# A change to a kernel

A Trainium2 kernel in raw Bass. Each change is traced through the code before it is run; then its result is given, and at the end why.

## The inputs

From the reference program:

~~~python
D_MODEL = 1024
BATCH = 1
SEQ = 256
DEPTH = 2
HEAD_DIM = 64
ATTN_Q_HEADS = 8
ATTN_KV_HEADS = 2
ATTN_GROUP = ATTN_Q_HEADS // ATTN_KV_HEADS
ATTN_WIDTH = ATTN_Q_HEADS * HEAD_DIM
ATTN_KV_WIDTH = ATTN_KV_HEADS * HEAD_DIM
WINDOW = 128
ATTN_BLOCK = 128
RWKV_HEADS = 8
RWKV_WIDTH = RWKV_HEADS * HEAD_DIM
DECAY_LORA = 64
ICLR_LORA = 64
GATE_LORA = 128
RWKV_SIZES = (RWKV_WIDTH, RWKV_WIDTH, RWKV_WIDTH, DECAY_LORA, ICLR_LORA, GATE_LORA)
RWKV_COLS = sum(RWKV_SIZES)
RWKV_LN_EPS = 64e-5
RET_HEADS = 8
RET_WIDTH = RET_HEADS * HEAD_DIM
RET_CHUNK = 128
ROPE_BASE = 10000.0
N_BRANCH = 3
IN_SIZES = (ATTN_WIDTH, ATTN_KV_WIDTH, ATTN_KV_WIDTH, RWKV_COLS,
            RET_WIDTH, RET_WIDTH, RET_WIDTH, RET_WIDTH, N_BRANCH * D_MODEL)
IN_WIDTH = sum(IN_SIZES)
D_FF = -((-8 * D_MODEL) // (3 * 256)) * 256
NORM_EPS = 1e-6
DEPTH_2 = 1
MIX_WIDTH = D_MODEL
MLSTM_WIDTH = MIX_WIDTH // 2
MLSTM_HEADS = 4
MLSTM_HEAD_DIM = MLSTM_WIDTH // MLSTM_HEADS
MLSTM_CHUNK = 128
def setup_inputs(seed=0):
    out = dict(first_inputs(seed))
    for name, value in second_inputs(seed + 1).items():
        if name != "x":
            out[name + "_2"] = value
    return out
def setup_inputs(seed=0):
    import zlib
    import numpy as np
    out = dict(_drawn_inputs(seed))
    spreads = {}
    factors = {'attn_q_norm_g': 8.0,
     'attn_k_norm_g': 8.0,
     'attn_sinks': 29.424,
     'rwkv_w2': 8.0,
     'rwkv_k_k': 7.343,
     'rwkv_k_a': 4.51,
     'rwkv_lnx_g': 4.644,
     'rwkv_lnx_b': 4.991,
     'b_ada_2': 2.696,
     'g_mix_2': 5.49,
     'conv_qk_b_2': 34.292,
     'mlstm_norm_g_2': 8.0,
     'conv_hy_b_2': 3.012,
     'hy_freq_2': 5.851,
     'hyena_norm_g_2': 8.0,
     'g_ffn_2': 5.645,
     'g_final_2': 8.007}
    for name, (base, spread) in spreads.items():
        noise = np.random.default_rng([zlib.crc32(name.encode()), seed]).standard_normal(out[name].shape)
        drawn = base * np.exp(spread * noise) if base else spread * noise
        out[name] = jnp.asarray(drawn.astype(out[name].dtype))
    for name, factor in factors.items():
        out[name] = (out[name] * factor).astype(out[name].dtype)
    return out
~~~

## The kernel

This version passes the check below. Parts that the changes do not touch are left out, as marked.

~~~python
import math
from contextlib import ExitStack
import numpy as np
import concourse.bass as bass
import concourse.mybir as mybir
from concourse.alu_op_type import AluOpType as ALU
F32 = mybir.dt.float32
U32 = mybir.dt.uint32
F32R = mybir.dt.float32r
ACT = mybir.ActivationFunctionType
AX = mybir.AxisListType.X
P = 128
T = 256
TT = T // P
D = 1024
KD = D // P
LAYERS = 2
# ... lines 18 to 75 left out
C_N = C_HALF + 2
PL_G1, PL_G2, PL_QN, PL_KN, PL_MU, PL_W0, PL_A0, PL_KK, PL_KA, PL_RK, PL_LG, PL_LB, PL_SINK = (
    0, 8, 16, 17, 18, 32, 36, 40, 44, 48, 52, 56, 60)
PL_N = PL_SINK + 16
# ... lines 80 to 164 left out
def build(nc, io):
    ctx = ExitStack()
    with ctx:
# ... lines 168 to 174 left out
        def sem(name):
            return ctx.enter_context(nc.semaphore(name))
        ring = sb("ring", [P, RING, SLOT])
        xT = sb("xT", [P, KD, T])
        hT = sb("hT", [P, KD, T])
        con = sb("con", [P, C_N])
        par = sb("par", [P, PL_N])
        lora = sb("lora", [P, 1024])
# ... lines 183 to 215 left out
        ident, ones, bd = con[:, C_ID:C_ID + P], con[:, C_ONES:C_ONES + P], con[:, C_BD:C_BD + P]
        perm = con[:, C_PERM:C_PERM + P]
# ... lines 218 to 240 left out
        SILU = proj[:, 24:28, :].rearrange("p a b -> p (a b)").rearrange("p (a b) -> p a b", b=512)
        high_0 = rounded("high_0", "work", 512, [SLOT])
        XU_H, XU_L = rounded("xu_h", "tri", 0, [KD, T]), rounded("xu_l", "tri", KD * T, [KD, T])
        high_a, high_f = rounded("high_a", "proj", 28 * T, [2, SLOT]), rounded("high_f", "work", 8192, [2, SLOT])
        ring_low = rounded("ring_low", "ring", 0, [RING, SLOT])
        XH_A, XL_A = rounded("xh_a", "work", 9216, [KD, T]), rounded("xl_a", "work", 11264, [KD, T])
        XH_F, hT_low = rounded("xh_f", "work", 3072, [KD, T]), rounded("hT_low", "hT", 0, [KD, T])
        HID_H, HID_low = rounded("hid_h", "proj", 28 * T, [FB, T]), rounded("hid_low", "proj", 0, [FB, T])
        def width(n):
            return FB * P if n >= S_DOWN else SLOT
        def high(n):
            if n == 0:
                return high_0
            tile, first = (high_a, 0) if n < S_OUT else (high_f, S_OUT)
            return tile[:, (n - first) % 2, :]
        mod_rows = w_(15360, 512)
        MOD2 = mod[:, :].rearrange("p (l b n) -> p l n b", l=LAYERS, n=4)
# ... lines 258 to 263 stand in the diff
        sq_ready, ss_ready, std_ready, h_ready = sem("sq_ready"), sem("ss_ready"), sem("std_ready"), sem("h_ready")
        act_taken, dve_taken, silu_ready = sem("act_taken"), sem("dve_taken"), sem("silu_ready")
        high_ready, low_dve, low_pool, vec_order = sem("high_ready"), sem("low_dve"), sem("low_pool"), sem("vec_order")
        names = """z_ready lora_in lora_done lora_out kk_sq kk_ss kk_std cum_ready exps_ready gram_in bonus_in bonus_ss
            bonus_out tok_ready tok_out gm_zero pool_made gram_ready gram_taken l_ready l_taken lm_zero q1_zero q1_ready tq_ready q0_ready qt_ready w1_ready w1_masked dq_ready
            rhs_ready rhs_out u_ready u_out y_ready y_out s_ready st_ready ln_in ln_ss ln_std ob_ready
            att_sq att_ss att_std att_qk att_tr att_kv sc_ready sc_max sc_exp p_ready pt_ready pt_out oa_ready oa_out
            rot_ready rot_out vr_ready vr_out dec_loaded rs_ready rs_out oc_psum oc_out oc_sq oc_ss oc_std oc_ready""".split()
        L = {n: sem(n) for n in names}
        (z_ready, lora_in, lora_done, lora_out, kk_sq, kk_ss, kk_std, cum_ready, exps_ready, gram_in, bonus_in, bonus_ss,
         bonus_out, tok_ready, tok_out, gm_zero, pool_made, gram_ready, gram_taken, l_ready, l_taken, lm_zero, q1_zero, q1_ready, tq_ready, q0_ready, qt_ready, w1_ready, w1_masked, dq_ready,
         rhs_ready, rhs_out, u_ready, u_out, y_ready, y_out, s_ready, st_ready, ln_in, ln_ss, ln_std, ob_ready,
         att_sq, att_ss, att_std, att_qk, att_tr, att_kv, sc_ready, sc_max, sc_exp, p_ready, pt_ready, pt_out, oa_ready, oa_out,
         rot_ready, rot_out, vr_ready, vr_out, dec_loaded, rs_ready, rs_out, oc_psum, oc_out, oc_sq, oc_ss, oc_std, oc_ready) = (L[n] for n in names)
        layer_sems = range(z_ready.num, oc_ready.num + 1)
        assert sorted(s.num for s in L.values()) == list(layer_sems)
        def done(l, q):
# ... lines 281 to 290 left out
        def hrow(h):
            return slice(HD * (h % 2), HD * (h % 2) + HD)
# ... lines 293 to 296 left out
        wrt = lora[:, 256:384].rearrange("p (k e) -> p k e", e=EXPERTS)
        hyw1, hyw2 = lora[0:33, 384:448], lora[0:64, 448:512]
        ARG, TRN = lora[0:64, 512:768], lora[0:64, 768:1024]
# ... lines 300 to 347 left out
        S = {n: again[i - 1] if 0 < i <= len(again) else sem(n) for i, n in enumerate(names2)}
# ... lines 349 to 355 left out
        BASE2 = START + LAYERS * LAYER_BLOCKS
        FULL2 = 32 * LAYERS * LAYER_SLOTS // RING
# ... lines 358 to 360 left out
        def second_sync(sp, load, by_rows):
            for n in range(TWO_SLOTS):
                if n < RING:
                    sp.wait_ge(block_done, BASE2 - (RING - 1 - n))
                else:
                    m = n - RING + 1
                    sp.wait_ge(block_done, BASE2 + (2 * m if m <= 8 else 16 + m - 8))
                s = n % RING
                if n < 8:
                    at, cols = IN2_ORDER[n]
                    by_rows(io["w_in_2"][0][:, at:at + cols], s, cols)
                else:
                    by_rows(io["w_out_2"][0][:, 256 * (n - 8):256 * (n - 7)], s, 256)
            sp.wait_ge(block_done, BASE2 + TWO_BLOCKS)
            with sp.Fori(0, EXPERTS) as e:
                for n in range(EXPERT_SLOTS):
                    sp.wait_ge(expert_slots, EXPERT_SLOTS * e + EXPERT_SLOTS + n - RING_E + 1)
                    sp.sem_inc(slot_freed, 1)
                    if n < 8:
                        w = io[("w_gate_2", "w_up_2")[n // 4]][0][e]
                        rows, cols = 2 * P, F_E
                        w = w[rows * (n % 4):rows * (n % 4 + 1), :]
                    else:
                        cols = D
                        w = io["w_down_2"][0][e][4 * P * (n - 8):4 * P * (n - 7), :]
                    by_rows(w, n % RING_E, cols, expert_slot(n))
            sp.wait_ge(h2_ready, 3)
            sp.dma_start(io["yT"].rearrange("(k p) t -> p k t", p=P), hT[:, :, :]).then_inc(out_done, 16)
            sp.wait_ge(out_done, 16)
        def second_pool(pool):
            pool.wait_ge(layer_go, LAYERS)
        def second_tensor(pe):
            nt = nc.tensor
            def norm_sums(n):
                for k in range(KD):
                    if k % 2 == 0:
                        pe.wait_ge(sq2, 4 * (n - 1) + k // 2 + 1)
                    mm = nt.matmul(PS[:, 2, 0:T], ones, SQ2[:, k, :], start=(k == 0), stop=(k == KD - 1))
                mm.then_inc(ss2, 1)
# ... lines 400 to 403 left out
            def product(q, weight, moving, kn, n_blocks=2, m=P, hyena_at=None):
# ... lines 405 to 409 left out
                for b in range(n_blocks):
                    for k in range(kn):
                        if b == 0 and k == hyena_at:
                            pe.wait_ge(cat_ready, 2)
                        mm = nt.matmul(PS[0:m, q % 2, T * b:T * (b + 1)], weight(b, k), moving(k), start=(k == 0), stop=(k == kn - 1))
# ... lines 415 to 560 left out
            def experts():
# ... lines 562 to 565 left out
                for b in YB:
                    nt.matmul(PS[:, b, :], ZERO, con[:, 0:512], start=True, stop=False, skip_group_check=True)
                pe.sem_inc(scattered, 1)
                with pe.Fori(0, EXPERTS) as e:
# ... lines 570 to 595 left out
                    for b in range(KD):
                        o = slice(64 * (b // 4), 64 * (b // 4) + 64)
                        mm = nt.matmul(PS[:, YB[b // 2], T * (b % 2):T * (b % 2 + 1)], YE[o, P * (b % 4):P * (b % 4 + 1)], GE[o, :],
                                       start=False, stop=False, skip_group_check=True)
                    mm.then_inc(scattered, 1)
            norm_sums(1)
            project_beside_filters()
            mlstm()
            hyena()
            out()
            pe.sem_inc(expert_slots, EXPERT_SLOTS)
            norm_sums(2)
            route()
            experts()
            norm_sums(3)
        def second_scalar(act):
            na = nc.scalar
            def root(n):
                act.wait_ge(ss2, n)
                na.activation(STD2, PS[:, 2, 0:T], ACT.Sqrt, bias=epsc, scale=1.0 / D).then_inc(std2, 1)
# ... lines 616 to 622 stand in the diff
            act.dma_start(hyw2, io["hy_w2_2"][0]).then_inc(two_loaded, 16)
            act.dma_start(HYW3[0:64, :], io["hy_w3_2"][0]).then_inc(two_loaded, 16)
            act.dma_start(DELTA, io["hy_deltas_2"].partition_broadcast(P).rearrange("p o n -> p (o n)")).then_inc(two_loaded, 16)
            def proj_out(lo, hi):
                for q in range(lo, hi):
                    act.wait_ge(block_done, BASE2 + q + 1)
                    at = IN2_BLOCKS[q // 2]
                    for b in range(2):
                        if at is None:
                            n = 2 * (q % 2) + b
                            ins = na.activation(G4[0:H2, n, :], PS[0:H2, q % 2, T * b:T * (b + 1)], ACT.Identity,
                                                bias=p2[0:H2, P2_BG + n:P2_BG + n + 1])
                        else:
                            n = at + 2 * (q % 2) + b
                            ins = na.activation(proj[:, n, :], PS[:, q % 2, T * b:T * (b + 1)], ACT.Sigmoid if at == 12 else ACT.Identity,
                                                bias=p2[:, P2_BIN + n:P2_BIN + n + 1])
                    ins.then_inc(act2, 1)
# ... lines 640 to 651 left out
            for n in range(2):
                proj_out(n, n + 1)
                act.wait_ge(f_arg, n + 1)
                na.activation(ARG, ARG, ACT.Sin).then_inc(f_sin, 1)
            proj_out(2, 3)
            act.wait_ge(f_abs, 1)
            for n in range(4):
                filter_windows(2 * n, 2 * n + 2)
                proj_out(3 + n, 4 + n)
            filter_spectra(0, 4)
            proj_out(7, 8)
# ... lines 663 to 672 left out
            proj_out(8, 9)
# ... lines 674 to 677 left out
            for h in range(H2):
# ... lines 679 to 682 left out
                proj_out(9 + 2 * h, min(11 + 2 * h, 16))
# ... lines 684 to 708 left out
        def second_vector(dve):
# ... lines 710 to 715 left out
            def square(n):
                x = slice(2 * n, 2 * n + 2)
                nv.tensor_tensor(SQ2[:, x, :], xT[:, x, :], xT[:, x, :], ALU.mult).then_inc(sq2, 1)
# ... lines 719 to 721 left out
            def norm(n, gain, shift):
                root(n)
                for k in range(KD):
                    ins = nv.scalar_tensor_tensor(hT[:, k, :], xT[:, k, :], gain[:, k:k + 1], RSTD2, ALU.mult, ALU.mult)
# ... lines 726 to 854 left out
            def residual(n, signal, gate, bank):
                for b in range(2):
                    k = 2 * n + b
                    ins = nv.scalar_tensor_tensor(xT[:, k, :], PS[:, bank, T * b:T * (b + 1)], mod[:, gate + k:gate + k + 1], xT[:, k, :],
                                                  ALU.mult, ALU.add)
                ins.then_inc(signal, 1)
            def low_tokens(lo, hi):
                for i in range(lo, hi):
                    t, c = i // 2, slice(512 * (i % 2), 512 * (i % 2) + 512)
# ... lines 864 to 935 left out
                residual(n, moe_sum, 40, b)
                dve.wait_ge(moe_sum, n + 1)
                square(n)
            root(3)
            for k in range(KD):
                ins = nv.scalar_tensor_tensor(hT[:, k, :], xT[:, k, :], p2[:, P2_GFIN + k:P2_GFIN + k + 1], RSTD2, ALU.mult, ALU.mult)
            ins.then_inc(h2_ready, 1)
        block = ctx.enter_context(nc.Block())
        @block.sync
        def _(sp):
            def load(slot, pieces):
                for dst, src in pieces:
                    sp.dma_start(dst, src).then_inc(ring_full[slot], 16)
            def by_rows(w, slot, cols, place=None):
                place = ring[:, slot, :] if place is None else place
                n = w.shape[0] // P
                c = w.shape[1]
# ... lines 953 to 959 stand in the diff
                        sp.wait_ge(block_done, START + LAYER_BLOCKS * l + SLOT_DONE[n - RING])
                    else:
                        sp.wait_ge(block_done, START + LAYER_BLOCKS * l - (RING - 1 - n))
                    sp.sem_inc(slot_freed, 1)
                    s = n % RING
                    if n in S_ADA:
                        by_rows(io["w_ada_2"][0].rearrange("d (l n) -> l d n", l=LAYERS)[l][:, 512 * S_ADA.index(n):512 * S_ADA.index(n) + 512], s, 512)
                    elif n < N_PROJ // 2:
                        by_rows(io["w_in"][l][:, IN_ORDER[n]:IN_ORDER[n] + 512], s, 512)
                    elif n < S_OUT:
                        by_rows(io[("w_attn_o", "w_rwkv_o", "w_ret_o")[S_MIX.index(n)]][l], s, D)
                    elif n < S_FFN:
                        by_rows(io["w_out"][l][:, 512 * (n - S_OUT):512 * (n - S_OUT + 1)], s, 512)
                    elif n < S_DOWN:
                        c = 256 * (n - S_FFN)
                        load(s, [(ring[:, s, 2048 * g:2048 * (g + 1)].rearrange("p (k n) -> p k n", n=256),
                                  io[("w_ffn_gate", "w_ffn_up")[g]][l][:, c:c + 256].rearrange("(k p) n -> p k n", p=P))
                                 for g in range(2)])
                    else:
                        c = P * (n - S_DOWN)
                        by_rows(io["w_ffn_down"][l][:, c:c + P], s, P)
            second_sync(sp, load, by_rows)
        @block.gpsimd
        def _(pool):
            pool.memset(bias[:, 0:1], EPS).then_inc(bias_set, 1)
            pool.memset(bias[:, 1:2], LNX_EPS).then_inc(bias_set, 1)
            pool.memset(bias[:, 2:3], 1.0).then_inc(bias_set, 1)
            def low_parts(l, lo, hi):
                for j in range(lo, hi):
                    n = SPLIT[j]
                    c = slice(width(n) // 2, width(n))
                    w = ring[:, n % RING, c]
# ... lines 992 to 998 stand in the diff
                pool.memset(LM, 0.0).then_inc(lm_zero, 1)
                low_parts(l, 3, 5)
                pool.memset(Q1, 0.0).then_inc(q1_zero, 1)
                low_parts(l, 5, SPLIT_A)
                pool.wait_ge(oa_out, 3)
                pool.memset(w_(9216, 3072), 0.0).then_inc(gm_zero, 1)
                cos = con[:, C_COS:C_COS + T].unsqueeze(1).broadcast_to([P, HB, T])
                for n, at in enumerate((B_RQ, B_RK)):
                    x = proj[:, at:at + HB, :]
                    pool.wait_ge(rot_ready, n + 1)
                    pool.tensor_tensor(x, x, cos, ALU.mult).then_inc(pool_made, 1)
                pool.wait_ge(oc_out, 1)
                pool.tensor_tensor(GATED, proj[:, B_RQ:B_RQ + HB, :], proj[:, B_RG:B_RG + HB, :], ALU.mult).then_inc(pool_made, 1)
                low_parts(l, SPLIT_A, SPLIT_A + 2)
                pool.wait_ge(layer_fin, 3 * (l + 1))
                pool.sem_clear(layer_sems)
                pool.sem_inc(layer_go, 1)
                low_parts(l, SPLIT_A + 2, len(SPLIT))
            second_pool(pool)
        @block.tensor
        def _(pe):
# ... lines 1020 to 1032 left out
                                   start=(k < 4), stop=(k >= 4))
                mm.then_inc(block_done, 1)
            def ada_columns(l):
                taken(l, Q_COLS)
                pe.wait_ge(dve_taken, taken_at(l, Q_ADA[-1]))
                for b in range(4):
                    mm = nt.matmul(PS[:, bank(l, Q_COLS), N_ADA * b:N_ADA * (b + 1)], mod_rows[:, P * b:P * (b + 1)], con[:, C_SEL:C_SEL + N_ADA],
                                   start=True, stop=True)
                mm.then_inc(block_done, 1)
            def product(l, q, weight, moving, kn, n_blocks=2):
                taken(l, q)
                for b in range(n_blocks):
                    for k in range(kn):
                        mm = nt.matmul(PS[:, bank(l, q), T * b:T * (b + 1)], weight(b, k), moving(k), start=(k == 0), stop=(k == kn - 1))
                mm.then_inc(block_done, 1)
            def first_product(l, i, q, n, weight):
                j = SPLIT.index(n)
                m = 2 * l + i
# ... lines 1051 to 1057 stand in the diff
                        if b == 0:
                            pe.wait_ge(xu_high, KD * m + k + 1)
# ... lines 1060 to 1076 stand in the diff
                pe.wait_ge(low_dve, len(SPLIT) * l + j + 1)
                pe.wait_ge(low_pool, len(SPLIT) * l + j + 1)
                taken(l, q)
                h, w = high(n), ring_low[:, n % RING, :]
                for b in range(n_blocks):
                    out = PS[:, bank(l, q), T * b:T * (b + 1)]
                    for k in range(kn):
                        c = weight(b, k)
                        nt.matmul(out, h[:, c:c + P], high_x[:, k, :], start=(k == 0), stop=False)
                        nt.matmul(out, w[:, c:c + P], high_x[:, k, :], start=False, stop=False)
                    if b == 0 and low_at is not None:
                        pe.wait_ge(h_ready, low_at)
                    for k in range(kn):
                        c = weight(b, k)
                        mm = nt.matmul(out, h[:, c:c + P], low_x[:, k, :], start=False, stop=(k == kn - 1))
                mm.then_inc(block_done, 1)
            def norm_sums(m, lo, hi):
                for k in range(lo, hi):
                    if k % 2 == 0:
                        pe.wait_ge(sq_ready, 4 * m + k // 2 + 1)
                    mm = nt.matmul(PS[:, 2, 0:T], ones, SQ[:, k, :], start=(k == 0), stop=(k == KD - 1))
                if hi == KD:
                    mm.then_inc(ss_ready, 1)
# ... lines 1100 to 1106 left out
            def split_project(l, lo, hi):
                for q in range(lo, hi):
# ... lines 1109 to 1111 left out
                    elif q == 1:
                        split_product(l, q, 0, w, XU_H, XU_L, KD)
# ... lines 1114 to 1121 left out
            def lora_products():
                pe.wait_ge(lora_in, 2)
                for b in range(HB):
                    mm = nt.matmul(PS[:, 2 + b // 2, T * (b % 2):T * (b % 2 + 1)], lora[0:64, P * b:P * (b + 1)],
                                   proj[0:64, B_LORA, :], start=True, stop=True)
                mm.then_inc(lora_done, 1)
                for b in range(HB):
                    mm = nt.matmul(PS[:, 4 + b // 2, T * (b % 2):T * (b % 2 + 1)], lora[64:128, P * b:P * (b + 1)],
                                   proj[64:128, B_LORA, :], start=True, stop=True)
                mm.then_inc(lora_done, 1)
                for b in range(HB):
                    mm = nt.matmul(PS[:, 6 + b // 2, T * (b % 2):T * (b % 2 + 1)], lora[:, 512 + P * b:512 + P * (b + 1)],
# ... lines 1134 to 1172 left out
            def rwkv_grams(t):
                cols = slice(P * t, P * (t + 1))
# ... lines 1175 to 1249 left out
            def attention(l):
# ... lines 1251 to 1261 left out
                for kv in range(2):
                    mm = nt.matmul(PS[:, 5, T * kv:T * (kv + 1)], con[:, C_DUP + P * kv:C_DUP + P * (kv + 1)], proj[:, B_AK, :],
# ... lines 1264 to 1335 left out
                pe.wait_ge(h_ready, 6 * l + 3)
                for n in range(2):
                    for i in range(2):
                        split_product(l, Q_OUT + 2 * n + i, S_OUT + n, lambda b, k: 512 * k + P * (2 * i + b), XH_F, hT_low, KD)
            def ffn(l):
                for n in range(N_FFN // 2):
                    for g in range(2):
                        q, w = Q_FFN + 2 * n + g, lambda b, k: 2048 * g + 256 * k + P * b
                        if n + g == 0:
                            first_product(l, 1, q, S_FFN, w)
                        elif n == 0:
                            split_product(l, q, S_FFN, w, XU_H, XU_L, KD)
                        else:
                            if n == 1 and g == 0:
                                pe.wait_ge(h_ready, 6 * l + 4)
                            split_product(l, q, S_FFN + n, w, XH_F, hT_low, KD, low_at=6 * l + 5 if n == 1 and g == 0 else None)
                pe.wait_ge(h_ready, 6 * l + 6)
# ... lines 1353 to 1363 stand in the diff
                split_project(l, 12, 2 * SPLIT_A)
                project(l, 2 * SPLIT_A, 18)
                rwkv_decayed()
                rwkv_triangles(0)
                project(l, 18, 19)
                rwkv_triangles(1)
                project(l, 19, 20)
                attention(l)
                project(l, 29, 30)
                rwkv_blocks_transposed(0)
                rwkv_grams(0)
                rwkv_blocks_transposed(1)
                rwkv_levels(l)
                rwkv_chunk(l, 0)
                rwkv_chunk(l, 1)
                rwkv_norm_and_retention(l)
                mix(l, 2, 0, 4)
                pe.sem_inc(layer_fin, 1)
                out(l)
                ffn(l)
            pe.wait_ge(dve_taken, taken_at(LAYERS - 1, LAYER_BLOCKS - 1))
            pe.wait_ge(layer_go, LAYERS)
            second_tensor(pe)
        @block.scalar
        def _(act):
            na = nc.scalar
            def proj_out(l, lo, hi):
                for q in range(lo, hi):
                    act.wait_ge(block_done, done(l, q))
                    f = ACT.Copy
                    if 2 * q >= B_GATE:
                        f = ACT.Sigmoid
                    elif 2 * q >= B_RG:
                        f = ACT.Silu
                    na.activation(proj[:, 2 * q:2 * q + 2, :].rearrange("p a b -> p (a b)"), PS[:, bank(l, q), :], f).then_inc(act_taken, 1)
            def high_weights(l, *slots):
                for n in slots:
                    act.wait_ge(ring_full[n % RING], full(l, n))
                    if n in (1, 2):
                        act.wait_ge(block_done, done(l, -1))
                    elif n - 2 in SPLIT:
                        act.wait_ge(block_done, done(l, SLOT_DONE[n - 2] - 1))
                    w = slice(0, width(n))
                    na.activation(high(n)[:, w], ring[:, n % RING, w], ACT.Copy).then_inc(high_ready, 1)
# ... lines 1408 to 1414 left out
            def lora_outputs():
                for n, (dst, col) in enumerate(((X1, PL_W0), (AT, PL_A0))):
                    act.wait_ge(lora_done, n + 1)
                    for b in range(HB):
                        na.activation(dst[:, b, :], PS[:, 2 + 2 * n + b // 2, T * (b % 2):T * (b % 2 + 1)], ACT.Sigmoid,
                                      bias=par[:, col + b:col + b + 1]).then_inc(lora_out, 1)
# ... lines 1421 to 1453 left out
            def rwkv_norm():
                act.wait_ge(y_ready, 2)
                act.dma_start(w_(9216, HEADS * 3 * P), io["decay"]).then_inc(dec_loaded, 16)
                act.wait_ge(ln_ss, 2)
                na.activation(X2[:, :, :].rearrange("p a b -> p (a b)"), banks(6, 2), ACT.Sqrt, bias=lnxc, scale=1.0 / HD).then_inc(ln_std, 1)
            def attention(l):
# ... lines 1460 to 1464 left out
                proj_out(l, 20, 22)
                act.wait_ge(att_tr, 2)
                na.activation(KDUP[:, :, :].rearrange("p a b -> p (a b)"), PS[:, 5, :], ACT.Copy).then_inc(att_kv, 1)
                for r, (t, heads) in enumerate(ROUNDS):
# ... lines 1469 to 1471 left out
                    proj_out(l, *BESIDE_SOFTMAX[r])
                    act.wait_ge(pt_ready, r + 1)
                    na.activation(PT[:, :, :].rearrange("p a b -> p (a b)"), banks(6, 2), ACT.Copy).then_inc(pt_out, 1)
                    proj_out(l, *BESIDE_COPY[r])
# ... lines 1476 to 1481 left out
                for t in range(TT):
                    na.activation(VRET[:, t, :], PS[:, 6 + t, :], ACT.Copy).then_inc(vr_out, 1)
                act.wait_ge(oc_psum, 1)
                na.activation(proj[:, B_RQ:B_RQ + HB, :].rearrange("p a b -> p (a b)"), banks(6, 2), ACT.Copy).then_inc(oc_out, 1)
                act.wait_ge(oc_ss, 1)
                na.activation(XR[:, :, :].rearrange("p a b -> p (a b)"), banks(2, 2), ACT.Sqrt, bias=epsc, scale=1.0 / HD).then_inc(oc_std, 1)
            def ffn(l):
                for n in range(N_FFN // 2):
                    if n == 0:
                        act.wait_ge(dve_taken, taken_at(l, Q_FFN))
                        na.activation(SILU[:, 0, :], SILU[:, 0, :], ACT.Silu).then_inc(silu_ready, 1)
                    else:
                        act.wait_ge(block_done, done(l, Q_FFN + 2 * n))
                        if n >= 2:
                            act.wait_ge(dve_taken, taken_at(l, Q_FFN + 2 * n - 3))
                        na.activation(SILU[:, n % 2, :], PS[:, bank(l, Q_FFN), :], ACT.Silu).then_inc(act_taken, 1)
                    high_weights(l, S_FFN + 2 + n)
# ... lines 1499 to 1525 stand in the diff
                proj_out(l, 9, 10)
                high_weights(l, 6)
                proj_out(l, 10, 11)
                lora_outputs()
                proj_out(l, 11, 12)
                rwkv_prep()
                high_weights(l, 7)
                proj_out(l, 12, 14)
                rwkv_exponentials()
                proj_out(l, 14, 18)
                rwkv_decayed()
                proj_out(l, 18, 20)
                attention(l)
                proj_out(l, 29, 30)
                rwkv_blocks_transposed(0)
                rwkv_blocks_transposed(1)
                rwkv_chunk(0)
                rwkv_chunk(1)
                rwkv_norm()
                retention()
                act.wait_ge(block_done, done(l, Q_MIX[1][-1]))
                act.wait_ge(oc_ready, 1)
                act.sem_inc(layer_fin, 1)
                high_weights(l, S_OUT, S_OUT + 1, S_FFN, S_FFN + 1)
                norm_root(2 * l + 1)
                ffn(l)
                if l + 1 < LAYERS:
                    high_weights(l + 1, 0)
            act.wait_ge(dve_taken, taken_at(LAYERS - 1, LAYER_BLOCKS - 1))
            act.wait_ge(layer_go, LAYERS)
            second_scalar(act)
        @block.vector
        def _(dve):
            nv = nc.vector
            count = [0]
            def link(ins):
                count[0] += 1
# ... lines 1563 to 1569 stand in the diff
            def high_part(h, x):
                return nv.tensor_copy(h, x)
            def low_part(low, x, h):
                return nv.tensor_tensor(low, x, h.bitcast(F32), ALU.subtract)
            def square(n):
                x = slice(2 * n, 2 * n + 2)
                nv.tensor_tensor(SQ[:, x, :], xT[:, x, :], xT[:, x, :], ALU.mult).then_inc(sq_ready, 1)
            def unscaled_high(k, gain):
                nv.tensor_scalar(XU_H[:, k, :], xT[:, k, :], par[:, gain + k:gain + k + 1], None, ALU.mult).then_inc(xu_high, 1)
            def unscaled_low(m, k, gain):
                dve.wait_ge(xu_high, KD * m + k + 1)
                nv.scalar_tensor_tensor(XU_L[:, k, :], xT[:, k, :], par[:, gain + k:gain + k + 1], XU_H[:, k, :].bitcast(F32),
                                        ALU.mult, ALU.subtract).then_inc(xu_low, 1)
            def norm_scale(m):
                dve.wait_ge(std_ready, m + 1)
                nv.reciprocal(RSTD, STD).then_inc(rstd_ready, 1)
                dve.wait_ge(rstd_ready, m + 1)
            rstd_wide = RSTD.unsqueeze(1).broadcast_to([P, 2, T])
            def norm(gain, high_x, low_x, ready):
                for k in range(KD):
                    ins = nv.scalar_tensor_tensor(hT[:, k, :], xT[:, k, :], par[:, gain + k:gain + k + 1], RSTD, ALU.mult, ALU.mult)
# ... lines 1591 to 1597 left out
            def rwkv_mix(l):
# ... lines 1599 to 1603 left out
                for b in range(RW_BLOCKS):
                    ins = nv.scalar_tensor_tensor(raw[:, b, :], SHIFT[:, b, :], par[:, PL_MU + b:PL_MU + b + 1], raw[:, b, :],
# ... lines 1606 to 1608 left out
            def rwkv_prep(l):
                dve.wait_ge(z_ready, 1)
                for b in range(HB):
                    ins = nv.tensor_scalar(KK[:, b, :], k[:, b, :], par[:, PL_KK + b:PL_KK + b + 1], None, ALU.mult)
                link(ins)
                nv.tensor_tensor(X3, KK, KK, ALU.mult).then_inc(kk_sq, 1)
                low_weights(l, 6)
                dve.wait_ge(lora_out, 8)
                for b in range(HB):
                    for t in range(TT):
                        c = slice(P * t, P * (t + 1))
# ... lines 1620 to 1628 left out
                low_weights(l, 7)
# ... lines 1630 to 1633 left out
                for b in range(HB):
                    ins = nv.tensor_scalar(Y[:, b, :], AT[:, b, :], -1.0, par[:, PL_KA + b:PL_KA + b + 1], ALU.add, ALU.mult)
# ... lines 1636 to 1645 left out
                for b in range(HB):
                    ins = nv.scalar_tensor_tensor(Y[:, b, :], r[:, b, :], par[:, PL_RK + b:PL_RK + b + 1], k[:, b, :], ALU.mult, ALU.mult)
                ins.then_inc(bonus_in, 1)
            def rwkv_triangles(t):
                mask = con[:, C_GRAM:C_GRAM + P].bitcast(U32).unsqueeze(1).broadcast_to([P, 4, P])
# ... lines 1651 to 1654 left out
            def diagonal_blocks():
                dve.wait_ge(l_taken, GROUPS)
                for n in range(P // BLOCK):
                    c = slice(BLOCK * n, BLOCK * (n + 1))
# ... lines 1659 to 1661 left out
                for n in range(2):
                    ins = nv.tensor_copy(XB.rearrange("p i c -> p (i c)")[:, BLOCK // 2 * n:BLOCK // 2 * n + (BLOCK + 1) * (BLOCK // 2 - 1) + 1:BLOCK + 1],
                                         con[:, C_HALF + n:C_HALF + n + 1].broadcast_to([P, BLOCK // 2]))
# ... lines 1665 to 1673 left out
            def solved_blocks():
                dve.wait_ge(q1_zero, 1)
                for n in range(P // BLOCK):
                    c = slice(BLOCK * n, BLOCK * (n + 1))
                    ins = nv.transpose(Q1[c, :, c].rearrange("p u (c h) -> p c h u", h=2), XB[c, :, :].rearrange("p i c -> p c i"))
                ins.then_inc(q1_ready, 1)
            def rwkv_grams(t):
# ... lines 1681 to 1684 left out
                mask = con[:, C_GRAM + P:C_GRAM + 4 * P].bitcast(U32)
# ... lines 1686 to 1700 left out
            def rwkv_levels(l):
                for lev in range(BASE_LEVEL, LEVELS):
                    at = C_LVL + P * (lev - BASE_LEVEL)
                    lm = con[:, at:at + P].unsqueeze(1).broadcast_to([P, 4, P])
# ... lines 1705 to 1728 left out
            def attention(l):
# ... lines 1730 to 1739 left out
                for b in range(HB):
                    ins = nv.scalar_tensor_tensor(r[:, b, :], r[:, b, :], par[:, PL_LB + b:PL_LB + b + 1], GT[:, b, :], ALU.add, ALU.mult)
                link(ins)
                for b in range(HB):
                    ins = nv.tensor_scalar(GT[:, b, :], GT[:, b, :], par[:, PL_LG + b:PL_LG + b + 1], None, ALU.mult)
# ... lines 1745 to 1749 left out
                nv.scalar_tensor_tensor(q, q, par[:, PL_QN:PL_QN + 1], ATS[:, 0:HB, :], ALU.mult, ALU.mult).then_inc(att_qk, 1)
                nv.scalar_tensor_tensor(kk, kk, par[:, PL_KN:PL_KN + 1], ATS[:, HB, :], ALU.mult, ALU.mult).then_inc(att_qk, 1)
                solve(0, 8)
                at = 0
                for rnd, (t, heads) in enumerate(ROUNDS):
# ... lines 1755 to 1757 left out
                    mask = con[:, C_BAND:C_BAND + w] if t else con[:, C_CAUSAL:C_CAUSAL + P]
                    sink = par[:, PL_SINK + at:PL_SINK + at + n]
# ... lines 1760 to 1779 left out
            def rwkv_norm_and_retention(l):
# ... lines 1781 to 1784 left out
                sin = con[:, C_SIN:C_SIN + T].unsqueeze(1).broadcast_to([P, HB, T])
# ... lines 1786 to 1812 left out
            def mix(l, br, lo, hi):
                for i in range(lo, hi):
# ... lines 1815 to 1826 left out
                    if br == 2:
# ... lines 1828 to 1833 left out
                        if i in (0, 3):
                            low_weights(l, S_OUT + i // 3)
            def residual(l, q0, n, blocks, next_slots, m, gain):
                for i in range(n):
                    dve.wait_ge(block_done, done(l, q0 + i))
                    x = xT[:, blocks * i:blocks * (i + 1), :]
# ... lines 1840 to 1848 left out
                    if i in next_slots:
                        low_weights(*next_slots[i])
            def ffn(l):
                for n in range(N_FFN // 2):
                    x, h = HID[:, 2 * n:2 * n + 2, :], HID_H[:, 2 * n:2 * n + 2, :]
                    silu = SILU[:, n % 2, :].rearrange("p (a b) -> p a b", b=T)
                    dve.wait_ge(block_done, done(l, Q_FFN + 2 * n + 1))
                    if n == 0:
                        nv.tensor_tensor(x, banks(bank(l, Q_FFN + 1), 1, 2, T), rstd_wide, ALU.mult).then_inc(dve_taken, 1)
                        dve.wait_ge(dve_taken, taken_at(l, Q_FFN + 1))
                        dve.wait_ge(silu_ready, l + 1)
                        link(nv.tensor_tensor(x, x, silu, ALU.mult))
                    else:
                        dve.wait_ge(act_taken, taken_at(l, Q_FFN + 2 * n))
                        nv.tensor_tensor(x, banks(bank(l, Q_FFN + 1), 1, 2, T), silu, ALU.mult).then_inc(dve_taken, 1)
                        dve.wait_ge(dve_taken, taken_at(l, Q_FFN + 2 * n + 1))
                    link(high_part(h, x))
                    ins = low_part(HID_low[:, 2 * n:2 * n + 2, :], x, h)
# ... lines 1867 to 1894 stand in the diff
                rwkv_chunk(l, 1)
                rwkv_norm_and_retention(l)
                dve.sem_inc(layer_fin, 1)
                mix(l, 2, 0, 4)
                residual(l, Q_OUT, N_OUT, 2, {1: (l, S_FFN)}, 2 * l + 1, PL_G2)
                low_weights(l, S_FFN + 1)
                norm_scale(2 * l + 1)
                dve.wait_ge(block_done, done(l, Q_FFN))
                nv.tensor_tensor(SILU[:, 0, :].rearrange("p (a b) -> p a b", b=T), banks(bank(l, Q_FFN), 1, 2, T), rstd_wide, ALU.mult)\
                    .then_inc(dve_taken, 1)
# ... lines 1905 to 1911 stand in the diff
                residual(l, Q_DOWN, N_DOWN, 1, after, 2 * (l + 1), PL_G1 if l + 1 < LAYERS else None)
            dve.wait_ge(dve_taken, taken_at(LAYERS - 1, LAYER_BLOCKS - 1))
            dve.wait_ge(layer_go, LAYERS)
            second_vector(dve)
_NATURAL = ["w_ada_2", "w_in", "w_attn_o", "w_rwkv_o", "w_ret_o", "w_out", "w_ffn_gate", "w_ffn_up", "w_ffn_down",
            "w_in_2", "w_out_2", "hy_w1_2", "hy_w2_2", "hy_w3_2", "hy_deltas_2", "w_gate_2", "w_up_2", "w_down_2"]
def kernel(**inputs):
    import concourse.bacc as bacc
    from concourse.bass_utils import run_bass_kernel_spmd
    a = {n: np.asarray(v) for n, v in inputs.items()}
    arrays = {n: np.ascontiguousarray(a[n]) for n in _NATURAL}
    blocks = lambda m: np.ascontiguousarray(m.reshape(KD, P, -1).transpose(1, 0, 2))
    one_more = lambda layers: np.stack(layers + [np.zeros_like(layers[0])])
    arrays["xT"] = blocks(a["x"][0].T)
    cond = np.zeros((P, KD, 64), a["c_2"].dtype)
    cond[:, :, 32] = a["c_2"].reshape(KD, P).T
    arrays["cond"] = cond
    arrays["ada_bias"] = columns(a["b_ada_2"][0])
    arrays["router"] = blocks(a["w_router_2"][0])
    arrays["layer_params"] = one_more([pack_layer(a, l) for l in range(LAYERS)])
    arrays["layer_lora"] = one_more([pack_lora(a, l) for l in range(LAYERS)])
    arrays["params_2"] = pack_second(a)
    arrays["constants"], arrays["decay"] = layer_constants()
    arrays["constants_2"] = second_constants()
    nc = bacc.Bacc("TRN2", target_bir_lowering=False, num_devices=1, dynamic_dma_scratch_size=1024)
    io = {}
    for n, v in arrays.items():
        v = arrays[n] = np.ascontiguousarray(v)
        io[n] = nc.dram_tensor(f"in_{n}", v.shape, mybir.dt.from_np(v.dtype), kind="ExternalInput").ap()
    io["yT"] = nc.dram_tensor("out_yT", (D, T), F32, kind="ExternalOutput").ap()
    build(nc, io)
    r = run_bass_kernel_spmd(nc, [{f"in_{n}": v for n, v in arrays.items()}], core_ids=[0])
    return np.ascontiguousarray(r.results[0]["out_yT"].T)[None]
~~~

## The check

Each version is built for the chip and then run in the instruction-level simulator with its race detector on. The run must end, and the outputs must be finite and agree with the reference within bounds. A version can fail by a data race, a semaphore race, a deadlock, NaN or inf, wrong values, a read of memory that it has not written, or a refusal by the build. The simulator fills memory that was never written with NaN and refuses most reads of bytes that still belong to an earlier tile. The race detector takes semaphore waits and drains, with what follows from them, as order. Queue order serves between TensorE's matmuls and transposes, except in the row-tile case below; on another engine it does not order a compute instruction's write after an earlier compute instruction's read, whatever the distance. It also counts as data races, when nothing orders them, two engines on one PSUM bank and 32-partition quadrant, reads included; two matmuls from different row tiles of one tiling mode into one bank and quadrant; and two Pool instructions in which different Q7 cores both read or both write the same 16 partitions, the cores being counted from each operand's start partition. A wait on an engine's compute instruction covers its earlier compute instructions. Most reads of SBUF or PSUM bytes last written under another tensor's name are refused, padding included.

## Change 1, to the kernel above

~~~diff
--- before.py
+++ after.py
@@ -258,6 +258,7 @@
         ring_full = [sem(f"ring_full{n}") for n in range(RING_E)]
         block_done = sem("block_done")
         const_loaded, par_loaded = sem("const_loaded"), sem("par_loaded")
+        x_loaded, lora_loaded, con_loaded = sem("x_loaded"), sem("lora_loaded"), sem("con_loaded")
         bias_set, slot_freed = sem("bias_set"), sem("slot_freed")
         layer_go, layer_fin = sem("layer_go"), sem("layer_fin")
         xu_high, xu_low, rstd_ready = sem("xu_high"), sem("xu_low"), sem("rstd_ready")
@@ -616,7 +617,8 @@
             def four_roots(n):
                 act.wait_ge(r_ss, n)
                 na.activation(E2F.rearrange("p a b -> p (a b)"), banks(2, 2), ACT.Sqrt, bias=epsc, scale=1.0 / P).then_inc(r_std, 1)
-            act.wait_ge(par_loaded, 32 * LAYERS)
+            act.wait_ge(par_loaded, 16 * LAYERS)
+            act.wait_ge(lora_loaded, 16 * LAYERS)
             act.dma_start(c2, io["constants_2"]).then_inc(two_loaded, 16)
             act.dma_start(wrt, io["router"]).then_inc(two_loaded, 16)
             act.dma_start(hyw1, io["hy_w1_2"][0]).then_inc(two_loaded, 16)
@@ -953,7 +955,6 @@
                 v = w.rearrange("(k p) n -> p k n", p=P)
                 r = place[:, 0:n * c].rearrange("p (k n) -> p k n", n=c)
                 load(slot, [(r[:, 0:n // 2], v[:, 0:n // 2]), (r[:, n // 2:n], v[:, n // 2:n])])
-            sp.wait_ge(const_loaded, 4 * 16)
             for l in range(LAYERS):
                 for n in range(LAYER_SLOTS):
                     if n >= RING:
@@ -992,7 +993,9 @@
                     pool.wait_ge(high_ready, len(SPLIT) * l + j + 1)
                     pool.tensor_tensor(ring_low[:, n % RING, c], w, high(n)[:, c].bitcast(F32), ALU.subtract).then_inc(low_pool, 1)
             for l in range(LAYERS):
-                low_parts(l, 0, 3)
+                if l == 0:
+                    pool.sem_inc(low_pool, 1)
+                low_parts(l, 0 if l else 1, 3)
                 if l:
                     pool.wait_ge(layer_go, l)
                 pool.wait_ge(block_done, done(l, 1))
@@ -1051,7 +1054,6 @@
                 h, w = high(n), ring_low[:, n % RING, :]
                 pe.wait_ge(high_ready, len(SPLIT) * l + j + 1)
                 taken(l, q)
-                norm_sums(m, 0, 4)
                 for b in range(2):
                     out = PS[:, bank(l, q), T * b:T * (b + 1)]
                     for k in range(KD):
@@ -1060,17 +1062,19 @@
                         c = weight(b, k)
                         nt.matmul(out, h[:, c:c + P], XU_H[:, k, :], start=(k == 0), stop=False)
                     if b == 0:
+                        if m == 0:
+                            pe.wait_ge(con_loaded, 16)
+                        norm_sums(m, 0, KD)
+                        pe.wait_ge(xu_low, KD * (m + 1))
+                    for k in range(KD):
+                        c = weight(b, k)
+                        nt.matmul(out, h[:, c:c + P], XU_L[:, k, :], start=False, stop=False)
+                    if b == 0:
                         pe.wait_ge(low_dve, len(SPLIT) * l + j + 1)
                         pe.wait_ge(low_pool, len(SPLIT) * l + j + 1)
                     for k in range(KD):
                         c = weight(b, k)
-                        nt.matmul(out, w[:, c:c + P], XU_H[:, k, :], start=False, stop=False)
-                    if b == 0:
-                        norm_sums(m, 4, KD)
-                        pe.wait_ge(xu_low, KD * (m + 1))
-                    for k in range(KD):
-                        c = weight(b, k)
-                        mm = nt.matmul(out, h[:, c:c + P], XU_L[:, k, :], start=False, stop=(k == KD - 1))
+                        mm = nt.matmul(out, w[:, c:c + P], XU_H[:, k, :], start=False, stop=(k == KD - 1))
                 mm.then_inc(block_done, 1)
             def split_product(l, q, n, weight, high_x, low_x, kn, n_blocks=2, low_at=None):
                 j = SPLIT.index(n)
@@ -1353,11 +1357,12 @@
                 for n in range(N_DOWN):
                     split_product(l, Q_DOWN + n, S_DOWN + n, lambda b, k: P * k, HID_H, HID_low, FB, 1)
             pe.sem_inc(block_done, START)
-            pe.wait_ge(const_loaded, 4 * 16)
             for l in range(LAYERS):
                 split_project(l, 0, 11)
                 if l:
                     pe.wait_ge(layer_go, l)
+                pe.wait_ge(const_loaded, 2 * 16)
+                pe.wait_ge(lora_loaded, 16 * (l + 1))
                 lora_products()
                 split_project(l, 11, 12)
                 rwkv_prep()
@@ -1499,27 +1504,28 @@
                     if n == 1 and l + 1 < LAYERS:
                         act.wait_ge(h_ready, 6 * l + 4)
                         act.dma_start(par[:, :], io["layer_params"][l + 1]).then_inc(par_loaded, 16)
-                        act.dma_start(lora[:, :], io["layer_lora"][l + 1]).then_inc(par_loaded, 16)
+                        act.dma_start(lora[:, :], io["layer_lora"][l + 1]).then_inc(lora_loaded, 16)
                 high_weights(l, *range(S_DOWN + 2, LAYER_SLOTS))
-            act.dma_start(con[:, :], io["constants"]).then_inc(const_loaded, 16)
-            act.dma_start(xT[:, :, :], io["xT"]).then_inc(const_loaded, 16)
+            act.dma_start(xT[:, :, :], io["xT"]).then_inc(x_loaded, 16)
+            act.dma_start(par[:, :], io["layer_params"][0]).then_inc(par_loaded, 16)
+            act.dma_start(con[:, :], io["constants"]).then_inc(con_loaded, 16)
+            act.dma_start(lora[:, :], io["layer_lora"][0]).then_inc(lora_loaded, 16)
             act.dma_start(cond[:, :, :], io["cond"]).then_inc(const_loaded, 16)
             act.dma_start(mod[:, :], io["ada_bias"]).then_inc(const_loaded, 16)
-            act.dma_start(par[:, :], io["layer_params"][0]).then_inc(par_loaded, 16)
-            act.dma_start(lora[:, :], io["layer_lora"][0]).then_inc(par_loaded, 16)
             act.dma_start(p2, io["params_2"]).then_inc(two_loaded, 16)
             act.wait_ge(bias_set, 3)
             high_weights(0, 0)
             for l in range(LAYERS):
-                high_weights(l, 1, 2)
+                high_weights(l, 1)
                 norm_root(2 * l)
+                high_weights(l, 2)
                 proj_out(l, 2, 4)
                 high_weights(l, 3)
                 proj_out(l, 4, 6)
                 high_weights(l, 4)
-                proj_out(l, 6, 8)
+                proj_out(l, 6, 7)
                 high_weights(l, 5)
-                proj_out(l, 8, 9)
+                proj_out(l, 7, 9)
                 if l:
                     act.wait_ge(layer_go, l)
                 lora_inputs()
@@ -1563,7 +1569,7 @@
                 ins.then_inc(vec_order, 1)
                 dve.wait_ge(vec_order, count[0])
             def low_weights(l, n):
-                c = slice(0, width(n) // 2)
+                c = slice(0, width(n) // 2 if l or n else width(n))
                 w = ring[:, n % RING, c]
                 dve.wait_ge(high_ready, len(SPLIT) * l + SPLIT.index(n) + 1)
                 nv.tensor_tensor(ring_low[:, n % RING, c], w, high(n)[:, c].bitcast(F32), ALU.subtract).then_inc(low_dve, 1)
@@ -1867,28 +1873,29 @@
                     if n == N_FFN // 2 - 1:
                         ins.then_inc(h_ready, 1)
                     low_weights(l, S_FFN + 2 + n)
-            dve.wait_ge(const_loaded, 4 * 16)
-            dve.wait_ge(bias_set, 3)
-            dve.wait_ge(par_loaded, 32)
+            dve.wait_ge(x_loaded, 16)
+            dve.wait_ge(par_loaded, 16)
             for i in range(KD):
                 unscaled_high(i, PL_G1)
             for n in range(4):
                 square(n)
-            low_weights(0, 0)
             for i in range(KD):
                 unscaled_low(0, i, PL_G1)
+            low_weights(0, 0)
+            dve.wait_ge(con_loaded, 16)
+            dve.wait_ge(const_loaded, 2 * 16)
+            dve.wait_ge(bias_set, 3)
             for l in range(LAYERS):
                 low_weights(l, 1)
                 norm_scale(2 * l)
                 scaled_tile(l, 0)
                 norm(PL_G1, XH_A, XL_A, 6 * l + 1)
                 scaled_tile(l, 1)
-                for n in range(2, 5):
+                for n in range(2, 6):
                     low_weights(l, n)
                 if l:
                     dve.wait_ge(layer_go, l)
                 rwkv_mix(l)
-                low_weights(l, 5)
                 rwkv_prep(l)
                 attention(l)
                 rwkv_chunk(l, 0)
@@ -1905,7 +1912,7 @@
                 norm(PL_G2, XH_F, hT_low, 6 * l + 4)
                 ffn(l)
                 if l + 1 < LAYERS:
-                    dve.wait_ge(par_loaded, 32 * (l + 2))
+                    dve.wait_ge(par_loaded, 16 * (l + 2))
                 after = {i: (l, S_DOWN + 2 + i) for i in range(N_DOWN - 2)}
                 if l + 1 < LAYERS:
                     after[N_DOWN - 2] = (l + 1, 0)
~~~

### Trace

1. Hunks in order.
 - 258: three new semaphores `x_loaded`, `lora_loaded`, `con_loaded`.
 - 616: ACT's wait before the second part's DMAs is split into `par_loaded` 16*LAYERS and `lora_loaded` 16*LAYERS.
 - 953: SP drops its wait on `const_loaded`.
 - 992: Pool does `sem_inc(low_pool, 1)` in place of its part of slot 0 in layer 0.
 - 1051/1060: `first_product` runs h*XU_H, then all norm sums (bank 2), then h*XU_L, then w*XU_H.
 - 1353: PE's `const_loaded` wait moves behind `split_project(l, 0, 11)`, with a lora wait beside it.
 - 1499: DMA order and semaphores change; `norm_root` stands before `high_weights(l, 2)`; `high_weights(l, 5)` stands before q=7 is taken.
 - 1563: DVE takes the full width for l=0, n=0.
 - 1867: DVE's initial waits and order change; slot 5's low part stands before `rwkv_mix`.
 - 1905: DVE's par wait is 16*(l+2).

2. Semaphore totals. `par_loaded` gets 16 from layer 0's DMA and 16 from the one DMA in `ffn` with `l + 1 < LAYERS`, so only at l=0: 32 in all. DVE waits 16, then 16*(0+2)=32. ACT's second part waits 32. `lora_loaded` likewise reaches 32; PE waits 16 at l=0, 32 at l=1. `const_loaded` now gets cond and mod, 32, and both waits are for 2*16. `con_loaded` and `x_loaded` get one DMA each, and the waits ask for the full 16. The Trainium skill's DMA page warns that two DMAs in flight on one semaphore can satisfy a partial wait. Are par's two ever in flight together? The second issues after `h_ready` 6l+4, which DVE raises only after its wait for 16. For lora, PE waited 16 before `lora_products`, long before that `h_ready`. `const_loaded` is waited only at its full total. No count is ambiguous.

3. Each loaded buffer against its first reader.
 - xT and par: `unscaled_high` on DVE, after `x_loaded` and `par_loaded` 16. ACT's first printed par read is the bias in `lora_outputs`, behind `lora_done`. PE reached that through `xu_high` from DVE, so par is landed by order.
 - con: PE's first read is `ones` in `norm_sums(0, 0, KD)`, directly behind `pe.wait_ge(con_loaded, 16)`. The high products before it read only `h` and `XU_H`. DVE waits `con_loaded` before the layer loop, while unscaled parts, squares and `low_weights(0, 0)` do not touch con. Pool's first con read is `cos`, behind `rot_ready` from PE.
 - bias: DVE waits `bias_set` before the loop; ACT still waits before `high_weights(0, 0)`, so `norm_root`'s bias is written.
 - lora: `lora_products` is behind the new wait. At l=1 the old cover was DVE's wait for both; now PE's own wait for 32 does it.

4. Does PE read `cond` before the moved `const_loaded` wait? The ada product body and `split_project`'s remaining lines are partly left out. The printed facts: slots 0 to 7 are all converted by `high_weights` and `low_weights`, and q=0 and 1 use slot 0, so q 0 to 10 consume slots 0 to 5. `by_rows` loads ada columns only for `n in S_ADA`. Those would have to be other slots, beyond 7, and ring slots are freed in order. An ada product inside q 0 to 10 is thus not supported by anything printed. The mod add on DVE comes after its wait for 2*16.

5. SP without its wait. At l=0, n<RING it waits `block_done >= START - (RING-1-n)`, met by `pe.sem_inc(block_done, START)`, which is PE's first instruction. Ring slots are not written by the constant DMAs. Only bandwidth changes.

6. Slot 0 low part at l=0. `c = slice(0, width(n) // 2 if l or n else width(n))` parses as one conditional for the end: full 0:SLOT at l=0, n=0; half elsewhere. At l=1, n=0 it is half, and `low_parts(1, 0, 3)` covers the other half. At l=0 Pool starts at j=1. So every byte of `ring_low` slot 0 is written by DVE under that name. The read of `ring` follows `high_ready` 1, behind ACT's `ring_full` wait. Reuse of slot 0 and of `high_0` waits on `block_done`, behind PE's `low_dve` wait.

7. `low_pool`. PE needs 1 for j=0: `sem_inc` gives it. Then j=1 gives 2, j=2 gives 3, so PE's thresholds len(SPLIT)*l+j+1 still match. Could j=1's increment be taken for j=0's? The `sem_inc` precedes j=1 in Pool's sequencer stream, and no Pool data stands behind value 1. `low_dve` stays in order too: slots 0,1,2,3,4,5,6.

8. `first_product` by hand, b=0: k=0 has start=True and clears the bits of its own bank; 8 high products; 8 norm sums into bank 2, with start at k=0 and stop at k=7; 8 XU_L products with start=False; 8 w*XU_H, the last with stop. b=1 then starts at columns T to 2T, and b=0 is complete, so clearing bits harms nothing. The old code too ran norm sums into bank 2 inside this open group, so the group's bank is another one, else its k=0 start would have broken values. All three terms are present once. `ss_ready` is raised since hi == KD. Bank 2 is first written later than before, behind the same `taken`.

9. Does the new wait order form a cycle? At m=0, PE waits `xu_low` 8, then `low_dve` 1. DVE issues 8 lows, then `low_weights(0, 0)`, which needs `high_ready` 1 from ACT; ACT needs only bias and ring there. DVE's later waits for con and const are on DMAs. ACT `high_weights(0, 1)` needs `done(l, -1)`, the previous end. `norm_root(0)` needs `ss_ready`, which needs PE's high products, sq and con: all available. Then `high_weights(l, 2)`; DVE meanwhile waits `std_ready`, then q=0, whose low parts exist. At m=1, PE needs S_FFN's parts, and DVE issues its low half in `residual` before `norm_scale`. At m=2, slot 0's high part is made at layer 0's end on ACT, its low half is in `after[N_DOWN - 2]`, and Pool's part heads its loop before `layer_go`.

10. Slot 5 earlier. ACT `high_weights(l, 5)` waits for slot 3's blocks, q=6 and 7. Before it ACT has taken q up to 6. Does q=7 need q=7's own evacuation? No; even with only two alternating banks it needs q=5, taken by `proj_out(l, 4, 6)`. Its weights need slot 3's parts: DVE makes them before slot 5, Pool at j=3 behind `done(l, 1)`. Then `proj_out(l, 7, 9)` needs q=8, from slot 4, whose high part precedes, whose DVE part precedes slot 5, and whose Pool part is j=4. DVE's slot 5 wait therefore ends before `rwkv_mix`, and `rwkv_mix`'s needs from ACT up to q=7 do not depend on DVE's mix. `high_a[1]` held slot 3, and ACT's wait covers its reads.

11. Swap of `norm_root` and `high_weights(l, 2)`: the high tile lies in proj from 28*T. STD's place is left out; both are ACT writes, and the old order wrote STD with high 2 still live, so they cannot overlap. `layer_sems` stays contiguous because the new names are made before that list. The total of semaphores cannot be formed from the printed lines; three more is small growth.

12. Weighing. No fault emerged. The riskiest new access is PE's read of `ones` without the global constant wait, closed by `pe.wait_ge(con_loaded, 16)`; next is the full-width slot 0 write, closed by PE's `low_dve` wait. Remaining doubts are the unseen ada lines and the semaphore count. The forecast is that the version ends with correct values.

Verdict before the run: it passes the check (chance of passing: 85 in 100).

### Result

The version passed the check. It also gave the right result on a Trainium2 chip.

## Why change 1 passed

A near version failed with a semaphore race:

~~~text
SemaphoreRace: PE (I-751) waits for semaphore $107 const_loaded >= 16, which can be met by Activation (I-8845) (incremented it to 16) and also by Activation (I-8848) (incremented it to 48): on hardware the wait may pass after either.
~~~

From that version to this one:

~~~diff
--- before.py
+++ after.py
@@ -259,5 +259,5 @@
         block_done = sem("block_done")
         const_loaded, par_loaded = sem("const_loaded"), sem("par_loaded")
-        x_loaded, lora_loaded = sem("x_loaded"), sem("lora_loaded")
+        x_loaded, lora_loaded, con_loaded = sem("x_loaded"), sem("lora_loaded"), sem("con_loaded")
         bias_set, slot_freed = sem("bias_set"), sem("slot_freed")
         layer_go, layer_fin = sem("layer_go"), sem("layer_fin")
@@ -1064,5 +1064,5 @@
                     if b == 0:
                         if m == 0:
-                            pe.wait_ge(const_loaded, 16)
+                            pe.wait_ge(con_loaded, 16)
                         norm_sums(m, 0, KD)
                         pe.wait_ge(xu_low, KD * (m + 1))
@@ -1362,5 +1362,5 @@
                 if l:
                     pe.wait_ge(layer_go, l)
-                pe.wait_ge(const_loaded, 3 * 16)
+                pe.wait_ge(const_loaded, 2 * 16)
                 pe.wait_ge(lora_loaded, 16 * (l + 1))
                 lora_products()
@@ -1509,5 +1509,5 @@
             act.dma_start(xT[:, :, :], io["xT"]).then_inc(x_loaded, 16)
             act.dma_start(par[:, :], io["layer_params"][0]).then_inc(par_loaded, 16)
-            act.dma_start(con[:, :], io["constants"]).then_inc(const_loaded, 16)
+            act.dma_start(con[:, :], io["constants"]).then_inc(con_loaded, 16)
             act.dma_start(lora[:, :], io["layer_lora"][0]).then_inc(lora_loaded, 16)
             act.dma_start(cond[:, :, :], io["cond"]).then_inc(const_loaded, 16)
@@ -1883,5 +1883,6 @@
                 unscaled_low(0, i, PL_G1)
             low_weights(0, 0)
-            dve.wait_ge(const_loaded, 3 * 16)
+            dve.wait_ge(con_loaded, 16)
+            dve.wait_ge(const_loaded, 2 * 16)
             dve.wait_ge(bias_set, 3)
             for l in range(LAYERS):
~~~

The easiest place to break is PE's first read of `con`. The change removes PE's opening wait `pe.wait_ge(const_loaded, 4 * 16)`, so `norm_sums(m, 0, KD)` would read `ones` with nothing behind it but `pe.wait_ge(con_loaded, 16)`. That wait is sound because one DMA alone increments `con_loaded`, and 16 is its whole count.

The near version put the `con` DMA on `const_loaded` together with `cond` and `mod`, and PE waited for 16 of a possible 48. The message says that this wait can be met by the increment to 16 and also by the one to 48; the constants DMA is likely the first and the `mod` DMA the second. The skill's DMA page gives the same rule: two DMAs in flight on one semaphore can fill a partial count before the first has landed. Here the two DMAs left on `const_loaded` are waited for only at their total, `2 * 16`.

`par_loaded` and `lora_loaded` do keep partial waits for 16. Their second DMA stands behind `act.wait_ge(h_ready, 6 * l + 4)`, which DVE reaches after its own par wait and, through PE's products, after the lora wait.

The reordered product still sums three terms, and layer 0's slot 0 low part is written in full by DVE.

The trace in hindsight. The forecast was right. Steps 2 and 3 decided it: full counts on `const_loaded`, and `con_loaded` before `ones`. Step 2 also named the partial-count hazard that the near version shows. In step 4, two blocks per slot do put q 0 to 10 in slots 0 to 5, though of the first two only q=1 is printed on slot 0; but "Those would have to be other slots, beyond 7" is a guess, as `S_ADA` is not printed. Steps 4, 8 (the bank), 10 (`rwkv_mix`) and 11 (the place of STD, the semaphore total) rest partly on left-out lines. The pass settles these doubts for the check, and the chip run gave the right result.

To carry over. When one start-up wait is split into earlier waits, check that each wait below a semaphore's total cannot be filled by another DMA in flight on it. Give a separate semaphore to a DMA that must be awaited alone, unless every other increment of the semaphore has already been waited for by the waiting engine, or is ordered after that wait or after the DMA's own increment.
